# Transformer block: differential attention, short convolution and gated feed-forward layer

A Trainium2 kernel in Tile, and a series of changes to it. Each change is traced through the code, then its result is given.

The kernel runs one block over 512 tokens of width 2048: a norm, input projections, attention and a short convolution, an output projection, and a gated feed-forward layer. ScalarE and VectorE split most fp32 matmul operands into a high and a low part, and TensorE sums three products per pair in PSUM; many of the projections use a scheme of seven products per quartet of weight blocks. Work is written as Python generators: a list of jobs goes forward while side generators such as `heads` and `stage` are stepped beside it. Operands pass through `ring_all`, a buffer of four quarters used in turn, and through pools whose tags have one, two or four slots. The framework derives the semaphores from overlapping accesses, and `tc.issue_after` adds some pure ordering edges.

## The inputs

The reference program's inputs, by name, type and shape:

~~~text
x: float32 [1, 512, 2048]
w_in: float32 [1, 2048, 6144]
w_out: float32 [1, 2048, 2048]
lambda_q1: float32 [1, 64]
lambda_k1: float32 [1, 64]
lambda_q2: float32 [1, 64]
lambda_k2: float32 [1, 64]
subln_gain: float32 [1, 128]
conv_w: float32 [1, 3, 1024]
conv_norm_gain: float32 [1, 1024]
rel_bias: float32 [32, 8]
w_gate: float32 [1, 2048, 5632]
w_up: float32 [1, 2048, 5632]
w_down: float32 [1, 5632, 2048]
norm_mix_pre: float32 [1, 2048]
norm_mix_post: float32 [1, 2048]
norm_ffn_pre: float32 [1, 2048]
norm_ffn_post: float32 [1, 2048]
~~~

## The kernel

This version passes the check below. Parts that the changes do not touch are left out, as marked.

~~~python
import math
from contextlib import ExitStack
import numpy as np
import concourse.bass as bass
import concourse.tile as tile
from concourse import mybir
from concourse._compat import with_exitstack
from concourse.masks import make_identity
F32 = mybir.dt.float32
F32R = mybir.dt.float32r
AF = mybir.ActivationFunctionType
ALU = mybir.AluOpType
PSUM = bass.MemoryType.PSUM
DRAM = bass.MemoryType.DRAM
P = 128
D = 2048
S = 512
NT = S // P
KC = D // P
A = 1024
NH = 8
HD = 128
QK = 64
FF = 5632
NB = 32
MAX_DISTANCE = 128
VL = 640
EPS = 1e-6
SUB_EPS = 1e-5
NP = 20
PLACES = ("post", "pre", "spare", "x0", "x1", "x2", "x3", "x4", "x5")
LAMBDA_INIT = 0.8 - 0.6 * math.exp(-0.3 * 0)
SCALE = QK**-0.5
MASKED = -3.0e38
# ... lines 35 to 46 left out
def trunk(ctx: ExitStack, tc: tile.TileContext, a, out):
    nc = tc.nc
    w_in, w_out, w_gate, w_up, w_down = (a[n][0] for n in ("w_in", "w_out", "w_gate", "w_up", "w_down"))
    x = a["x"][0]
    out = out[0]
    const = ctx.enter_context(tc.tile_pool(name="const", bufs=1))
    small = ctx.enter_context(tc.tile_pool(name="small", bufs=4))
    wp = ctx.enter_context(tc.tile_pool(name="wp", bufs=2))
    dram = ctx.enter_context(tc.tile_pool(name="dram", bufs=1, space=DRAM))
    ps = ctx.enter_context(tc.tile_pool(name="ps", bufs=4, space=PSUM))
    def mm_bank(name):
        return ps.tile([P, 512], F32, tag="mm", name=name)
    def aux_bank(name):
        return ps.tile([P, 512], F32, tag="aux", name=name)
    high = ctx.enter_context(tc.tile_pool(name="high", bufs=1, side="right"))
    acts = high.tile([P, 2 * NT * KC * P + 144], F32R, name="acts")
    act_hi, act_lo, ffn_hi, ffn_lo = (
        acts[:, o : o + NT * KC * P].rearrange("p (t k n) -> p t k n", k=KC, n=P)
        for o in (16, 144 + NT * KC * P, 0, 128 + NT * KC * P)
    )
    ring = [1]
    ring_all = high.tile([P, 4 * D + 256], F32R, name="ring_all")
    def ring_tile(n, m, shift=0):
        i = ring[0] = (ring[0] + 1) % 4
        return ring_all[:, D * i + 128 * (i // 2) + shift :][:, : n * m].rearrange("p (n m) -> p n m", n=n)
    ident = const.tile([P, P], F32, name="ident")
    make_identity(nc, ident)
    ones = const.tile([P, P], F32, name="ones")
    nc.gpsimd.memset(ones, 1.0)
    mhalf = const.tile([P, 4], F32, name="mhalf")
    nc.gpsimd.memset(mhalf, -0.5)
    def split(hi, lo, src):
        first = nc.scalar.copy(hi, src)
        second = nc.vector.tensor_tensor(out=lo, in0=src, in1=hi.bitcast(F32), op=ALU.subtract)
        return first.ins, second.ins
    def rsqrt_mean(ss, n, width, eps, name):
        v = small.tile([P, n], F32, tag=f"v{n}", name=f"v_{name}")
        nc.vector.tensor_scalar(out=v, in0=ss, scalar1=1.0 / width, scalar2=eps, op0=ALU.mult, op1=ALU.add)
        r = small.tile([P, n], F32, tag=f"r{n}", name=f"r_{name}")
        nc.gpsimd.tensor_tensor(out=r, in0=v, in1=mhalf[:, :n], op=ALU.pow)
        return r
    def load_raw(src, n, m, name):
        raw = wp.tile([P, n, m], F32, tag="raw", name=f"raw_{name}")
        nc.sync.dma_start(raw, src.rearrange("(n p) m -> p n m", p=P))
        return raw
    def ring_parts(raw, n, m):
        hi = ring_tile(n, m)
        lo = ring_tile(n, m)
        split(hi, lo, raw)
        return hi, lo
    def load_chunk(src, n, m, name, parts=None):
        raw = load_raw(src, n, m, name)
        if parts is None:
            return ring_parts(raw, n, m)
        hi, lo = parts(name)
        split(hi, lo, raw)
        return hi, lo
    def mm3_steps(o, lhi, llo, rhi, rlo, start, stop, shared=False):
        kw = {"skip_group_check": True} if shared else {}
        yield nc.tensor.matmul(o, lhsT=lhi, rhs=rhi, start=start, stop=False, **kw).ins
        yield nc.tensor.matmul(o, lhsT=lhi, rhs=rlo, start=False, stop=False, **kw).ins
        yield nc.tensor.matmul(o, lhsT=llo, rhs=rhi, start=False, stop=stop, **kw).ins
    def mm3(*args, **kw):
        for _ in mm3_steps(*args, **kw):
            pass
    def to_act(t, xn, k4, name):
# ... lines 113 to 121 left out
        )
    def scale_rows(xn, xt, r, gB, k4):
        cs = slice(k4 * 512, (k4 + 1) * 512)
        nc.vector.scalar_tensor_tensor(
# ... lines 126 to 129 left out
    done_ = object()
    def add_job(specs, go, ahead=1):
        jobs.append((specs, go, ahead))
    def side_step():
# ... lines 134 to 152 left out
    start = tc.tile_pool(name="start", bufs=1)
    with start as sp:
        xts, vch, early = [], [], []
        gB = sp.tile([P, D], F32, tag="gain", name="g_norm_mix_pre")
        def load_x(t):
            xt = sp.tile([P, D], F32, tag="x", bufs=NT, name=f"x_{t}")
            for c in range(2 if t == 0 else 1):
                cs = slice(c * 1024, (c + 1) * 1024) if t == 0 else slice(0, D)
                nc.sync.dma_start(xt[:, cs], x[t * P : (t + 1) * P, cs])
            xts.append(xt)
        def load_gain(c):
            cs = slice(c * 1024, (c + 1) * 1024)
            nc.sync.dma_start(gB[:, cs], a["norm_mix_pre"][0:1, cs].broadcast_to([P, 1024]))
        def part(n):
            def parts(name):
                return (
                    sp.tile([P, 4, 512], F32R, tag=f"hi{n}", name=f"hi_{name}"),
                    sp.tile([P, 4, 512], F32R, tag=f"lo{n}", name=f"lo_{name}"),
                )
            return parts
        def v_spec(cg, q4):
            c0 = 2 * A + cg * 512
            return w_in[q4 * 512 : (q4 + 1) * 512, c0 : c0 + 512], 4, 512, f"v{cg}_{q4}"
        vb = [mm_bank(f"pv_0_{t}") for t in range(NT)]
        def v_part(t, q4):
            for k in range(4):
                kc = 4 * q4 + k
                mm3(vb[t], act_hi[:, t, kc, :], act_lo[:, t, kc, :], vch[q4][0][:, k, :], vch[q4][1][:, k, :], kc == 0, kc == KC - 1)
        def first_norm(t):
            xn = sp.tile([P, D], F32, tag="xn", bufs=2, name=f"xn_{t}")
            ss = small.tile([P, 2], F32, tag="ss2", name=f"ss_{t}")
            for c in range(2):
                cs = slice(c * 1024, (c + 1) * 1024)
                with tc.issue_after(made_w[0] if t == 1 else made_act[t - 1][0]) if t else ExitStack():
                    nc.scalar.activation(xn[:, cs], xts[t][:, cs], AF.Square, accum_out=ss[:, c : c + 1])
            nc.vector.tensor_add(ss[:, 0:1], ss[:, 0:1], ss[:, 1:2])
            r = rsqrt_mean(ss[:, 0:1], 1, D, EPS, f"pre{t}")
            for k4 in range(4):
                scale_rows(xn, xts[t], r, gB, k4)
                moved, made_act[t] = to_act(t, xn, k4, f"pre{t}")
                if t == 0:
                    constants(4 if k4 == 3 else 1, moved)
        made_act, made_w = {}, []
        def constants(n, after=None):
            b = aux_bank("warm")
            with tc.issue_after(after) if after else ExitStack():
                for _ in range(n):
                    nc.tensor.matmul(b[:, :P], lhsT=ones, rhs=ident, start=True, stop=True)
        def v_load(q4):
            if q4 >= 2:
                vch.append(load_chunk(*v_spec(0, q4), part(q4)))
                return
            raw = load_raw(*v_spec(0, q4))
            vch.append((ring_tile(4, 512), ring_tile(4, 512)))
            for k in range(4):
                with tc.issue_after(made_act[0][0]), tc.issue_after(made_act[0][1]):
                    made_w[:] = split(*(x_[:, k, :] for x_ in vch[q4]), raw[:, k, :])
        def bias_rows():
            oh = sp.tile([NB, VL], F32, tag="oh", name="oh")
            nc.sync.dma_start(oh, a["bucket_rows"])
            rb = sp.tile([NB, NH], F32, tag="rb", name="rb")
            nc.sync.dma_start(rb, a["rel_bias"])
            vec = sp.tile([NH, VL], F32, tag="vec", name="vec")
            for i in range(2):
                b = aux_bank(f"pvec_{i}")
                nc.tensor.matmul(b[:NH, : VL // 2], lhsT=rb, rhs=oh[:, i * (VL // 2) : (i + 1) * (VL // 2)], start=True, stop=True)
                nc.vector.tensor_copy(vec[:, i * (VL // 2) : (i + 1) * (VL // 2)], b[:NH, : VL // 2])
            d1 = dram.tile([NH, VL], F32, name="d1")
            nc.scalar.dma_start(d1, vec)
            d2 = dram.tile([P, NH, VL], F32, name="d2")
            nc.scalar.dma_start(d2, bass.AP(d1.tensor, d1.offset, [[0, P], [VL, NH], [1, VL]]))
            return d2
        load_x(0)
        load_gain(0)
        load_gain(1)
        constants(26)
        first_norm(0)
        v_load(0)
        v_part(0, 0)
        v_load(1)
        load_x(1)
        v_part(0, 1)
# ... lines 235 to 244 left out
        for t in range(2, NT):
# ... lines 246 to 248 left out
            for q4 in range(4):
                v_part(t, q4)
                if t == NT - 1 and q4 < 2:
                    early.append(load_chunk(*v_spec(1, q4)))
    wino = ExitStack()
    wn = wino.enter_context(tc.tile_pool(name="wino", bufs=1))
    t_all = wn.tile([P, 8 * D + 16], F32R, name="t_all")
    odd_raw = [wn.tile([P, D], F32, name=f"odd{i}") for i in range(2)]
    lamv = wn.tile([P, 4, QK], F32, name="lamv")
    for i, n in enumerate(("lambda_q1", "lambda_k1", "lambda_q2", "lambda_k2")):
        nc.sync.dma_start(lamv[:, i, :], a[n][0:1, :].broadcast_to([P, QK]))
    lamd = const.tile([P, 2], F32, name="lamd")
    for i in range(2):
        nc.vector.tensor_tensor_reduce(
            out=lamv[:, 2 * i, :], in0=lamv[:, 2 * i, :], in1=lamv[:, 2 * i + 1, :], scale=1.0, scalar=0.0,
            op0=ALU.mult, op1=ALU.add, accum_out=lamd[:, i : i + 1],
        )
    lame = const.tile([P, 2], F32, name="lame")
    nc.scalar.activation(lame, lamd, AF.Exp)
    nlam = const.tile([P, 1], F32, name="nlam")
    nc.vector.tensor_sub(nlam, lame[:, 1:2], lame[:, 0:1])
    nc.vector.tensor_scalar_add(nlam, nlam, -LAMBDA_INIT)
    gsub = const.tile([P, 1], F32, name="gsub")
    nc.sync.dma_start(gsub, a["subln_gain"].rearrange("o e -> e o"))
    nc.vector.tensor_scalar_mul(gsub, gsub, 1.0 - LAMBDA_INIT)
    gcv = const.tile([P, 8], F32, name="gcv")
    cw = const.tile([P, 3, 8], F32, name="cw")
    with nc.allow_non_contiguous_dma(reason="a few small vectors"):
        nc.sync.dma_start(gcv, a["conv_norm_gain"][0].rearrange("(j p) -> p j", p=P))
        for i in range(3):
            nc.sync.dma_start(cw[:, i, :], a["conv_w"][0, i].rearrange("(j p) -> p j", p=P))
    vd = dram.tile([P, NT, A], F32, name="vd")
    qkd = dram.tile([P, NH, 2, S], F32, name="qkd")
    def evacuate(cg, t, bank):
        if t % 2 == 0:
            tmp["v"] = wn.tile([P, 2, 512], F32, tag="r", bufs=2, name=f"r_v{cg}_{t}")
        nc.scalar.copy(tmp["v"][:, t % 2, :], bank)
        if t % 2:
            nc.sync.dma_start(vd[:, t - 1 : t + 1, cg * 512 : (cg + 1) * 512], tmp["v"])
    tmp = {}
    for t in range(NT):
        evacuate(0, t, vb[t])
    at = ctx.enter_context(ExitStack())
    ap_ = aT = cT = v_sb = sqacc = klos = None
    def open_attn(_):
        nonlocal ap_, aT, cT, v_sb, sqacc, klos
        wino.close()
        ap_ = at.enter_context(tc.tile_pool(name="attn", bufs=1))
        v_sb = ap_.tile([P, NT, A], F32, name="v_sb")
        aT = ap_.tile([P, NH, S], F32, name="aT")
        cT = ap_.tile([P, 8, S], F32, name="cT")
        sqacc = ap_.tile([P, S], F32, name="sqacc")
        klos = [ap_.tile([P, 2, S], F32R, name=f"klo{i}") for i in range(2)]
        for t in klos:
            nc.gpsimd.memset(t.bitcast(F32), 0.0)
        return
        yield
    def load_attn(_):
        load_qk(0)
        nc.sync.dma_start(v_sb, vd)
        nc.sync.dma_start(cT[:, 0:2, :], yd)
        side.append(heads(range(NH)))
        return
        yield
    def job_v(cg, q4, banks):
        def go(ch):
            (hi, lo), = ch
            for t in range(NT):
                if q4 == 0:
                    banks.append(mm_bank(f"pv_{cg}_{t}"))
                for k in range(4):
                    kc = 4 * q4 + k
                    mm3(banks[t], act_hi[:, t, kc, :], act_lo[:, t, kc, :], hi[:, k, :], lo[:, k, :], kc == 0, kc == KC - 1)
                if q4 == 3:
                    evacuate(cg, t, banks[t])
                    if t < 2:
                        load_qk_raw(0, t)
                    else:
                        prepare_qk(t - 2)
                yield
        add_job([v_spec(cg, q4)], go, ahead=1 if q4 < 3 else 0)
    def col_spec(w, c0, half, name):
        return w[half * 1024 : (half + 1) * 1024, c0 : c0 + 256], 8, 256, f"{name}_{half}"
    def job_cols(w, c0, name, done, finer=False):
        banks = []
        def part(half):
            def go(ch):
                (hi, lo), = ch
                for j in range(2):
                    if half == 0:
                        banks.append(mm_bank(f"pc_{name}_{j}"))
                    for k in range(8):
                        kc = 8 * half + k
                        cs = slice(j * P, (j + 1) * P)
                        mm3(banks[j], hi[:, k, cs], lo[:, k, cs], act_hi[:, :, kc, :], act_lo[:, :, kc, :], kc == 0, kc == KC - 1)
                        if finer and k == 3:
                            yield
                    if half == 1:
                        done(j, banks[j])
                    yield
            return go
        for half in range(2):
            add_job([col_spec(w, c0, half, name)], part(half))
    T_PLACE = {5: 0, 7: 1, 6: 2, 4: 3}
    COLS_QK = [(n % 2) * A + (n // 2) * 256 for n in range(8)] + [5 * A, 4 * A]
    LAST_QK, CLOSE_QK = len(COLS_QK) - 1, (1, 4)
    order_qk = [
        (q, i) for q in range(LAST_QK + 1) for i in ((1, 2, 5, 7, 6, 3, 4) if q in CLOSE_QK else (1, 5, 7, 2, 6, 3, 4))
    ]
    raws_qk, operands_qk = {}, {}
    def t_part(i, part):
        return t_all[:, 16 + (2 * T_PLACE[i] + part) * D :][:, :D].rearrange("p (t k n) -> p t k n", t=2, n=P)
    def t_sums():
        for tau in range(2):
            a_, b_, c_, d_ = (odd_raw[j // 2][:, 1024 * (j % 2) :][:, :1024] for j in range(4))
            def whole(o, t, half):
                h_, l_ = (x_[:, t, 8 * half : 8 * half + 8, :].rearrange("p k n -> p (k n)").bitcast(F32) for x_ in (act_hi, act_lo))
                nc.vector.tensor_add(o, h_, l_)
            def keep(i, src):
                split(*(t_part(i, part)[:, tau].rearrange("p k n -> p (k n)") for part in range(2)), src)
            whole(a_, 2 + tau, 0)
            whole(b_, tau, 0)
            nc.vector.tensor_sub(b_, a_, b_)
            keep(5, b_)
            yield
            whole(c_, 2 + tau, 1)
            nc.vector.tensor_sub(a_, c_, a_)
            keep(7, a_)
            yield
            nc.vector.tensor_sub(b_, c_, b_)
            keep(6, b_)
            yield
            whole(d_, tau, 1)
            nc.vector.tensor_sub(d_, d_, b_)
            keep(4, d_)
            yield
    def load_qk_raw(q, half):
        if half == 0:
            if q % 2 == 0:
                raws_qk[q] = [wp.tile([P, 8, 256], F32, tag="raw", name=f"raw_qk{q}_{i}") for i in range(2)]
# ... lines 389 to 394 left out
    def combine_qk(q, s):
        (p11, p21), (p12, p22) = ((r[:, :, :P], r[:, :, P:]) for r in raws_qk[q])
        if s == 1:
            tmp["s1"] = wn.tile([P, 8, P], F32, tag="s1", name=f"s1_{q}")
# ... lines 399 to 405 left out
    def prepare_qk(n):
        if n >= len(order_qk):
            return
        q, i = order_qk[n]
        if n == 0:
            combine_qk(0, 1)
        if i in (7, 6, 3):
            combine_qk(q, {7: 3, 6: 2, 3: 4}[i])
        (p11, p21), (p12, p22) = ((r[:, :, :P], r[:, :, P:]) for r in raws_qk[q])
        src = {1: p11, 2: p12, 3: p12, 4: p22, 5: tmp["s1"], 6: p21, 7: p21}[i]
        w = ring_tile(16, P, 16).rearrange("p (a k) m -> p a k m", a=2)
        split(w[:, 0], w[:, 1], src)
        operands_qk[n] = w
        if i == 4 and q < LAST_QK - 1:
            for half in range(2):
                load_qk_raw(q + 2, half)
    def moving_qk(i, part):
        if i in T_PLACE:
            return t_part(i, part)
# ... lines 425 to 440 left out
    yd = dram.tile([P, 2, S], F32, name="yd")
    def short_conv(u, y):
        nc.vector.tensor_mul(u, u, y)
        for n in range(2):
            nc.vector.tensor_scalar_mul(y[:, n, :], u[:, n, :], cw[:, 2, n : n + 1])
            for i in (1, 0):
                k = 2 - i
                nc.vector.scalar_tensor_tensor(
                    out=y[:, n, k:], in0=u[:, n, : S - k], scalar=cw[:, i, n : n + 1], in1=y[:, n, k:], op0=ALU.mult, op1=ALU.add
                )
        nc.sync.dma_start(yd, y)
    def project(_):
# ... lines 453 to 455 left out
        for n, (q, i) in enumerate(order_qk):
# ... lines 457 to 459 left out
            if i == 1:
                st["q1"] = wn.tile([P, 256], F32, tag="q1", bufs=2, name=f"q1_{q}")
                nc.scalar.copy(st["q1"], st["a"][:, :256])
            if i == 7:
                r = st["r", q] = wn.tile([P, 1024], F32, tag="r", bufs=2, name=f"r_{q}")
                q57 = wn.tile([P, 512], F32, tag="q57", name=f"q57_{q}")
                nc.scalar.copy(q57, st["b"])
                nc.vector.tensor_add(r[:, 768:], q57[:, :256], q57[:, 256:])
            if i == 6:
                u = st["u"] = wn.tile([P, 256], F32, tag="u", bufs=2, name=f"u_{q}")
                nc.vector.tensor_add(u, st["a"][:, 256:], st["q1"])
                nc.vector.tensor_add(r[:, 768:], r[:, 768:], u)
                nc.scalar.copy(r[:, :256], st["a"][:, :256])
            if i == 4:
                mid = r[:, 256:768].rearrange("p (h n) -> p h n", h=2)
                b = st["b"].rearrange("p (h n) -> p h n", h=2)
                nc.vector.tensor_tensor(out=mid, in0=b, in1=st["u"][:, None, :].broadcast_to([P, 2, 256]), op=ALU.add)
                if q < 8:
                    h = 2 * (q // 2)
                    nc.sync.dma_start(qkd[:, h : h + 2, q % 2, :], r.rearrange("p (h n) -> p h n", h=2))
            if i == 3 and q < LAST_QK:
                combine_qk(q + 1, 1)
            while ready < n + 4:
                prepare_qk(ready)
                ready += 1
            if (q, i) == (LAST_QK, 1):
                raw_h = [load_raw(*col_spec(w_in, 5 * A + 256, half, "h1")) for half in range(2)]
            if q == LAST_QK and i in (6, 4):
                name = f"h1_{(6, 4).index(i)}"
                preloaded[name] = ring_parts(raw_h.pop(0), 8, 256)
        short_conv(*(st["r", q].rearrange("p (h n) -> p h n", h=2) for q in (8, 9)))
    qk = {}
    def load_qk(h):
        if h < NH:
            nc.sync.dma_start(aT[:, 6:8, :], qkd[:, h])
    halves = ((slice(0, QK), slice(QK, P)), (slice(QK, P), slice(0, QK)))
    def prepare_head(h):
        q = ap_.tile([P, 2, S], F32R, tag="q", bufs=2, name=f"q_{h}")
        k = ap_.tile([P, 2, S], F32R, tag="k", bufs=2, name=f"k_{h}")
# ... lines 499 to 509 left out
        load_qk(h + 1)
    def heads(hs):
        at_ = [(h, qt) for h in hs for qt in range(NT)]
        st = {}
        prepare_head(0)
        yield
        for i in range(len(at_) + 4):
            if i < len(at_):
                scores(*at_[i], st)
            if 2 <= i <= len(at_) + 1:
                values(*at_[i - 2], st)
            if 1 <= i <= len(at_):
                weights(*at_[i - 1], st)
            if 4 <= i and at_[i - 4][1] == NT - 1:
                head_out(at_[i - 4][0], st)
            if i < len(at_) and at_[i][1] == 1 and at_[i][0] < NH - 1:
                prepare_head(at_[i][0] + 1)
            yield
    def scores(h, qt, st):
        if qt == 0:
            bt = ap_.tile([P, S], F32, tag="bt", bufs=2, name=f"bt_{h}")
# ... lines 531 to 535 left out
            v = ap_.tile([P, NT, 2, HD], F32R, tag="v", bufs=2, name=f"v_{h}")
# ... lines 537 to 546 left out
        e = ap_.tile([P, 2, (384, S)[qt % 2]], F32, tag=f"e{qt % 2}", name=f"e_{h}_{qt}")
        mx = small.tile([P, 2], F32, tag="mx", name=f"mx_{h}_{qt}")
        sm = small.tile([P, 2], F32, tag="sm", name=f"sm_{h}_{qt}")
# ... lines 550 to 559 left out
        rs = small.tile([P, 2], F32, tag="rs", name=f"rs_{h}_{qt}")
# ... lines 561 to 567 left out
    def weights(h, qt, st):
# ... lines 569 to 574 left out
        whi, wlo = (
            ap_.tile([P, (384, S)[qt % 2]], F32R, tag=f"w{i}{qt % 2}", name=f"w{i}_{h}_{qt}") for i in ("hi", "lo")
# ... lines 577 to 579 left out
    def values(h, qt, st):
# ... lines 581 to 593 left out
        sq = ap_.tile([P, HD], F32, tag="sq", name=f"sq_{h}")
        ssa = small.tile([P, NT], F32, tag="ssa", name=f"ssa_{h}")
        for t in range(NT):
            nc.scalar.activation(sq, an[:, t, :], AF.Square, accum_out=ssa[:, t : t + 1])
        r = rsqrt_mean(ssa, NT, HD, SUB_EPS, f"sub{h}")
        nc.vector.tensor_tensor(out=an, in0=an, in1=r[:, :, None].broadcast_to([P, NT, HD]), op=ALU.mult)
    def head_out(h, st):
        an = st.pop(("an", h))
        pt = aux_bank(f"pta_{h}")
        for t in range(NT):
            nc.tensor.transpose(pt[:, t * P : (t + 1) * P], an[:, t, :], ident)
        nc.scalar.activation(aT[:, h, :], pt, AF.Copy, scale=gsub)
    held = {}
    def done_h(j, b):
        t = ap_.tile([P, S + 2], F32, tag="hs", bufs=2, name=f"hs_{j}")
        nc.gpsimd.memset(t[:, 0:2], 0.0)
        nc.scalar.copy(t[:, 2:], b)
        held[j] = t
    def done_c(jj):
        def done(j, b):
            u = held.pop(j)
            nc.vector.tensor_mul(u[:, 2:], b, u[:, 2:])
            n = 2 * jj + j
            y = cT[:, n, :]
            nc.vector.tensor_scalar_mul(y, u[:, 2 : S + 2], cw[:, 2, n : n + 1])
            for i in (1, 0):
                nc.vector.scalar_tensor_tensor(
                    out=y, in0=u[:, i : S + i], scalar=cw[:, i, n : n + 1], in1=y, op0=ALU.mult, op1=ALU.add
                )
        return done
    def done_b(jj):
        def done(j, b):
            n = 2 * jj + j
            y = cT[:, n, :]
            nc.vector.tensor_mul(y, b, y)
            if n == 0:
                nc.scalar.activation(sqacc, y, AF.Square)
            else:
                sq = ap_.tile([P, S], F32, tag="hs", bufs=2, name=f"sq_{n}")
                nc.scalar.activation(sq, y, AF.Square)
                nc.vector.tensor_add(sqacc, sqacc, sq)
        return done
    banks = []
    for q4 in range(4):
        job_v(1, q4, banks)
    side.append(t_sums())
    add_job([], project, ahead=0)
    add_job([], open_attn, ahead=0)
    for p in range(1, 4):
        job_cols(w_in, 5 * A + p * 256, f"h{p}", done_h)
        if p == 1:
            add_job([], load_attn)
            job_cols(w_in, 3 * A, "b0", done_b(0), finer=True)
        job_cols(w_in, 4 * A + p * 256, f"c{p}", done_c(p))
        job_cols(w_in, 3 * A + p * 256, f"b{p}", done_b(p), finer=p == 1)
    def as_tokens(t):
        return t.rearrange("p (t n) -> p t n", n=P)
    def conv_norm():
        yield
        p4 = aux_bank("p4")
        for t in range(NT):
            nc.tensor.matmul(p4[:, t : t + 1], lhsT=sqacc[:, t * P : (t + 1) * P], rhs=ones[:, 0:1], start=True, stop=True)
        rc = rsqrt_mean(p4[:, :NT], NT, 1024, EPS, "conv")
        dg = ap_.tile([P, NT, P], F32, tag="hs", bufs=2, name="dg")
        for t in range(NT):
            nc.vector.tensor_scalar_mul(dg[:, t, :], ident, rc[:, t : t + 1])
        yield
        yield
        prc = aux_bank("prc")
        nc.tensor.matmul(prc, lhsT=ones, rhs=dg.rearrange("p t n -> p (t n)"), start=True, stop=True)
        for k in range(8):
            nc.vector.scalar_tensor_tensor(
                out=cT[:, k, :], in0=prc, scalar=gcv[:, k : k + 1], in1=cT[:, k, :], op0=ALU.mult, op1=ALU.mult
            )
            split(act_hi[:, :, 8 + k, :], act_lo[:, :, 8 + k, :], as_tokens(cT[:, k, :]))
        at.close()
        yield
    def to_mix(_):
# ... lines 672 to 677 left out
        yield
    add_job([], to_mix)
    late = {}
    ss4 = [small.tile([P, 4], F32, tag="ss4", name=f"ss4_{t}") for t in range(NT)]
    x1d = dram.tile([NT, P, D], F32, name="x1d")
    hx = dram.tile([2, P, 7, 2, NP, P], F32, name="hx")
    hl = dram.tile([2, P, 4, S], F32, name="hl")
    HEAD = 4
    STAGED = [(0, i) for i in (1, 5, 2, 7, 6, 3, 4)] + [(q, i) for q in range(1, HEAD) for i in (1, 2)]
    stg = dram.tile([len(STAGED), P, D], F32, name="stg")
    def place(tag, dtype=F32, shape=(P, D)):
        count = late["count"] = late.get("count", 0) + 1
        name = f"{tag}_{count}"
        return late["mp" if tag[0] == "m" else "fp"].tile(list(shape), dtype, tag=tag, bufs=1, name=name)
    mids = ctx.enter_context(ExitStack())
    def open_ffn(_):
        late["fp"] = ctx.enter_context(tc.tile_pool(name="ffn", bufs=1))
        for n in PLACES:
            place(n)
        late["fp"].tile([P, 512], F32, tag="qd", bufs=1, name="qd")
        late["mp"] = mids.enter_context(tc.tile_pool(name="mids", bufs=1))
        late["mix"] = [place(f"m{t}") for t in range(NT)]
        late["post"], late["pre"] = place("post"), place("pre")
        for n in ("post", "pre"):
            w = a["norm_mix_post" if n == "post" else "norm_ffn_pre"]
            nc.sync.dma_start(late[n], w[0:1, :].broadcast_to([P, D]))
        side.append(stage())
        return
        yield
    def two_parts(n):
        return lambda *_: tuple(place(f"x{n + i}", F32R, (P, 4, 512)) for i in range(2))
    def evac_mix(cg, t, b):
        m = late["mix"][t][:, cg * 512 : (cg + 1) * 512]
        nc.scalar.activation(m, b, AF.Square, accum_out=ss4[t][:, cg : cg + 1])
        nc.vector.tensor_mul(m, b, late["post"][:, cg * 512 : (cg + 1) * 512])
    def x_half(t, half):
        return late["mix"][t][:, half * 1024 : (half + 1) * 1024]
    def act_half(t, half):
        return tuple(x_[:, t, 8 * half : 8 * half + 8, :].rearrange("p k n -> p (k n)") for x_ in (ffn_hi, ffn_lo))
    def t_half(n, tau):
# ... lines 718 to 720 left out
    def t1(tau):
        nc.vector.tensor_sub(x_half(tau, 0), x_half(2 + tau, 0), x_half(tau, 0))
        split(*act_half(2 + tau, 0), x_half(tau, 0))
    def t3(tau):
        nc.vector.tensor_sub(x_half(2 + tau, 0), x_half(2 + tau, 1), x_half(2 + tau, 0))
        split(*t_half(3, tau), x_half(2 + tau, 0))
    def t2(tau):
        nc.vector.tensor_sub(x_half(tau, 0), x_half(2 + tau, 1), x_half(tau, 0))
        split(*t_half(2, tau), x_half(tau, 0))
    def t4(tau):
        nc.vector.tensor_sub(x_half(tau, 1), x_half(tau, 1), x_half(tau, 0))
        split(*t_half(4, tau), x_half(tau, 1))
# ... lines 733 to 741 left out
    def residual_in(t):
        late["x", t] = place(f"x{4 + t % 2}")
        nc.sync.dma_start(late["x", t], x[t * P : (t + 1) * P, :])
    def residual(t):
        macc, xt = late["mix"][t], late["x", t]
        ss = small.tile([P, 1], F32, tag="ss1", name=f"ssm_{t}")
        nc.vector.reduce_sum(ss, ss4[t], axis=mybir.AxisListType.X)
        r = rsqrt_mean(ss, 1, D, EPS, f"mix{t}")
        sx = small.tile([P, 4], F32, tag="ss4b", name=f"ssx_{t}")
# ... lines 751 to 755 left out
        ss2 = small.tile([P, 1], F32, tag="ss1", name=f"ssn_{t}")
# ... lines 757 to 777 left out
        if t == 3:
# ... lines 779 to 787 left out
            yield
    def out_spec(cg, q4, parts=None):
        return w_out[q4 * 512 : (q4 + 1) * 512, cg * 512 : (cg + 1) * 512], 4, 512, f"o{cg}_{q4}", parts
    def out_part(b, t, q4, hi, lo, first, last_):
# ... lines 792 to 795 left out
        def go(ch):
            for t in range(NT):
                if q4 == 0:
                    banks.append(mm_bank(f"po_{cg}_{t}"))
                out_part(banks[t], t, q4, *ch[0], q4 == 0, q4 == 3)
                if q4 == 3:
                    evac_mix(cg, t, banks[t])
                yield
        add_job([out_spec(cg, q4)], go, ahead=2 if (cg, q4) == (2, 3) else 1)
    def out_last(ch):
        for t in range(2):
            residual_in(t)
        for t in range(NT):
# ... lines 809 to 812 left out
            for q4 in range(4):
# ... lines 814 to 817 left out
                if q4 == 3:
                    evac_mix(3, t, b)
                    side.append(residual(t))
                yield
    for cg in range(3):
        banks = []
        for q4 in range(4):
            job_out(cg, q4, banks)
            if (cg, q4) == (0, 2):
                add_job([], open_ffn)
    add_job([out_spec(3, q4, {1: two_parts(0), 2: two_parts(2)}.get(q4)) for q4 in range(4)], out_last, ahead=0)
    NC = FF // 256
    quartets = [(n // 2, n % 2) for n in range(2 * NC)]
    order = [(q, i) for p in (0, 2) for i in (1, 2) for q in (p, p + 1)]
    CLOSE, CLOSE_D = (5, 7, 12, 24), (2,)
    PLAIN, NEAR, NEAR_D = (1, 5, 7, 2, 6, 3, 4), (1, 2, 5, 7, 6, 3, 4), (1, 5, 3, 7, 2, 6, 4)
    order += [
        (q, i)
        for q in range(2 * NC)
        for i in ((5, 7, 3, 6, 4) if q == 0 else (5, 7, 6, 3, 4) if q < HEAD else NEAR if q in CLOSE else PLAIN)
    ]
    order[-3:-1] = order[-2:-4:-1]
    raws, heads_raw, operands, psq, slots, begun, made = {}, {}, {}, {}, {}, {}, {}
    def slot(kind):
        tag, first, width, count = {
            "sg": ("m0", 0, 1024, 2), "s1": ("m1", 0, 1024, 1), "q1": ("m1", 1024, 256, 2), "u": ("m1", 1536, 256, 2),
            "q57": ("m2", 0, 512, 2), "r": ("m2", 1024, 1024, 1),
        }[kind]
        if ("tmp", tag) not in late:
            late["tmp", tag] = place(tag)
        k = slots[kind] = slots.get(kind, -1) + 1
        o = first + (k % count) * width
        return late["tmp", tag][:, o : o + width]
    def quartet_cols(q, n=256):
        c, up = quartets[q]
        return (w_up if up else w_gate)[:, c * 256 : c * 256 + n].rearrange("(k p) m -> p k m", p=P)
    def load_quartet(q):
        if q % 2 == 0:
            r = [wp.tile([P, 8, 256], F32, tag="raw", name=f"raw_q{q}_{i}") for i in range(2)]
# ... lines 857 to 861 left out
    def load_head(q, tag):
        heads_raw[q] = place(tag, F32, (P, 16, P))
        nc.sync.dma_start(heads_raw[q], quartet_cols(q, 128))
# ... lines 865 to 885 left out
    def combine(q, s):
        (p11, p21), (p12, p22) = ((r[:, :, :P], r[:, :, P:]) for r in raws[q])
        if s == 1:
            t = slot("s1") if q else place("spare")[:, :1024]
            tmp["s1"] = t.rearrange("p (k m) -> p k m", k=8)
            nc.vector.tensor_add(tmp["s1"], p21, p22)
        elif s == 3:
            nc.vector.tensor_sub(p21, p11, p21)
        elif s == 2:
            nc.vector.tensor_sub(p21, p22, p21)
        else:
            nc.vector.tensor_sub(p12, p12, p21)
# ... lines 898 to 902 left out
    def prepare(n):
        if n >= len(order):
            return prepare_down(n - len(order))
        q, i = order[n]
        if (q, i) in STAGED:
            if n < 2 or (q, i) in ((0, 7), (0, 6)):
                w = wp.tile([P, 16, P], F32R, tag="raw", name=f"w_{q}_{i}")
            elif n == 2:
                w = place("spare", F32R, (P, 16, P))
            else:
                w = ring_tile(16, P)
            nc.sync.dma_start(w.rearrange("p k m -> p (k m)").bitcast(F32), stg[STAGED.index((q, i))])
            operands[n] = w.rearrange("p (a k) m -> p a k m", a=2)
        else:
            src = source(q, i)
            if i == 7 and q >= HEAD:
                combine(q, 3)
            if i == (3 if q == last_q else 6):
                combine(q, 2)
            if i == 3:
                combine(q, 4)
            w = ring_tile(16, P).rearrange("p (a k) m -> p a k m", a=2)
            made[q, i] = split(w[:, 0], w[:, 1], src)
            operands[n] = w
        if i == 4:
            if q < last_q - 1:
                load_quartet(q + 2)
            elif q == last_q - 1:
                for j in (0, 1):
                    load_block(0, j)
                load_block(0, 2)
            else:
                load_block(0, 3)
    def in_tiles(x_):
        return x_.rearrange("p (t k n) -> p t k n", t=2, n=P)
    def moving(i, part, k):
        x_ = (ffn_hi, ffn_lo)[part]
        if i in (1, 2):
# ... lines 941 to 943 left out
        return in_tiles(late[{6: 2, 7: 3, 4: 4}[i]][part])[:, :, k, :]
    def steps_of(n):
        q, i = order[n]
        pq = psq.setdefault(q, {})
# ... lines 948 to 953 left out
        bank, half = {1: "a0", 2: "a1" if q < HEAD else "a0", 5: "b0", 7: "b1", 3: "b0", 4: "b1", 6: "d1"}[i]
        o = pq[bank][:, 256 * int(half) :][:, :256]
        w = operands.pop(n)
        for k in range(8):
            first = k == 0 and (i in (1, 5) or (i == 6 and q < HEAD))
            yield from mm3_steps(o, w[:, 0, k, :], w[:, 1, k, :], moving(i, 0, k), moving(i, 1, k), first, k == 7, True)
    def in_turn(steps, n, later, count):
        if later:
            early = steps(later)
            for _ in range(count):
                last = next(early)
        mine, after = begun.pop((steps, n), (None, last if later else None))
        with tc.issue_after(after) if after else ExitStack():
            all_ = list(mine or steps(n))
        if later:
            begun[steps, later] = early, all_[0]
    def product(n):
        q, i = order[n]
        close, count = (i == 2 and q in CLOSE), 4
        if (q, i) == (0, 3):
            close, count = True, 7
        in_turn(steps_of, n, n + 1 if close else None, count)
    def gather(n):
        q, i = order[n]
        early, (c, up), pq = q < HEAD, quartets[q], psq[q]
        if i == (5 if early else 1):
            tmp["q1", q] = slot("q1")
            copy = nc.scalar.copy(tmp["q1", q], pq["a"][:, :256])
            if q in CLOSE and ("silu", q - 1) in tmp:
                with tc.issue_after(copy.ins):
                    tmp.pop(("silu", q - 1))()
        if i == 7:
            tmp["r", q] = slot("r") if up else slot("sg")
            if not up:
                tmp["sg", c] = tmp["r", q]
            q57 = tmp["q57", q] = slot("q57")
            nc.scalar.copy(q57, pq["b"])
            nc.vector.tensor_add(tmp["r", q][:, 768:], q57[:, :256], q57[:, 256:])
        if i == 6:
            u = tmp["u", q] = slot("u")
            nc.vector.tensor_add(u, pq["d"][:, 256:], tmp["q1", q])
            nc.vector.tensor_add(tmp["r", q][:, 768:], tmp["r", q][:, 768:], u)
            if early:
                nc.vector.tensor_add(tmp["r", q][:, :256], pq["a"][:, 256:], tmp["q1", q])
            else:
                nc.scalar.copy(tmp["r", q][:, :256], pq["a"][:, :256])
        if i != 4:
            return
        u, r = tmp["u", q], tmp["r", q]
        mid = r[:, 256:768].rearrange("p (h n) -> p h n", h=2)
        b = pq["b"].rearrange("p (h n) -> p h n", h=2)
        nc.vector.tensor_tensor(out=mid, in0=b, in1=u[:, None, :].broadcast_to([P, 2, 256]), op=ALU.add)
        if not up:
            silu = lambda: nc.scalar.activation(r, r, AF.Silu)
            if q + 1 in CLOSE:
                tmp["silu", q] = silu
            else:
                silu()
    BLOCK = {1: 0, 7: 1, 2: 2, 4: 3, 5: 4, 6: 5, 3: 6}
# ... lines 1013 to 1046 left out
    FIRST = (0, 7, 14, NP)
    HALVES = ((0, 4), (4, 7))
# ... lines 1049 to 1054 left out
    def pairs(g, hf):
        n = FIRST[g + 1] - FIRST[g]
        return range(HALVES[hf][0], min(HALVES[hf][1], n)) if n == 7 else range(3 * hf, 3 * hf + 3)
    def load_block(s, j):
# ... lines 1059 to 1061 left out
        if j in (1, 2):
            t = wp.tile([P, 8, 256], F32, tag="raw", name=f"raw_b{s}_{j}")
# ... lines 1064 to 1143 left out
    def gather_down(n):
# ... lines 1145 to 1148 left out
        if "f" not in late:
            mids.close()
            late["sums"] = ctx.enter_context(tc.tile_pool(name="sums", bufs=1))
            late["f"] = late["sums"].tile([P, NT, D], F32, name="f")
# ... lines 1153 to 1156 left out
        )
        def onto(f, x_, first=False):
            if first:
                nc.scalar.copy(f, x_)
            else:
                nc.vector.tensor_add(f, f, x_)
        bank = lambda i: two(pd[s, i])
        if i == 1:
            tmp["qd"] = late["fp"].tile([P, 512], F32, tag="qd", bufs=1, name=f"qd_{s}")
# ... lines 1166 to 1183 left out
    def ffn(_):
# ... lines 1185 to 1187 left out
        for n, (q, i) in enumerate(order):
            product(n)
            yield
            gather(n)
            if n == 4:
                load_quartet(1)
            if q + 1 < HEAD and i in (6, 3):
                combine(q + 1, {6: 1, 3: 3}[i] if q else {3: 1, 6: 3}[i])
            elif q < last_q and i == 3:
                with tc.issue_after(made[q, 3][1]) if q == HEAD else ExitStack():
                    combine(q + 1, 1)
            while ready < n + (5 if ready < ng and order[ready] in STAGED else 4):
                prepare(ready)
                ready += 1
            if i == 7 and q > 0:
                finish(q - 1)
            if i == 6 and q > 0:
                store_h(q - 1)
            if q == last_q:
# ... lines 1207 to 1232 left out
    def tail_loads(i, hf):
# ... lines 1234 to 1239 left out
        if i in (7, 3):
            cg = 0 if i == 7 else 1
            tmp["tail", cg] = tail_raw(cg, wp.tile([P, 4, 512], F32, tag="raw", name=f"raw_t{cg}"))
# ... lines 1243 to 1254 left out
    def down_last(_):
        for t in range(NT):
# ... lines 1257 to 1262 left out
            ssf = small.tile([P, n], F32, tag=f"ss{n}", name=f"ssf_{t}")
            for at_, (cg, c0, w_) in enumerate(pieces):
# ... lines 1265 to 1275 left out
                if at_ == n - 1:
                    ss = small.tile([P, 1], F32, tag="ss1", name=f"ssl_{t}")
                    v = small.tile([P, 1], F32, tag="v1", name=f"v_fin{t}")
                    nc.vector.reduce_sum(ss, ssf, axis=mybir.AxisListType.X)
                    mean = nc.vector.tensor_scalar(out=v, in0=ss, scalar1=1.0 / D, scalar2=EPS, op0=ALU.mult, op1=ALU.add)
                    r = small.tile([P, 1], F32, tag="r1", name=f"r_fin{t}")
                    nc.gpsimd.tensor_tensor(out=r, in0=v, in1=mhalf[:, :1], op=ALU.pow)
                with tc.issue_after(mean.ins) if (t, at_) == (NT - 1, n - 1) else ExitStack():
                    nc.vector.tensor_mul(m, m, late["gfin"][:, cs])
                if c0 + w_ == 512:
                    yield
            for c in range(4):
                cs = slice(c * 512, (c + 1) * 512)
                nc.vector.scalar_tensor_tensor(
                    out=xt[:, cs], in0=late["f"][:, t, cs], scalar=r, in1=xt[:, cs], op0=ALU.mult, op1=ALU.add
                )
                (nc.scalar if c % 2 else nc.sync).dma_start(out[t * P : (t + 1) * P, cs], xt[:, cs])
    add_job([], ffn, ahead=0)
    add_job([], down_last, ahead=0)
    preloaded = {}
    run_jobs(early)
_INS = [
    "x", "w_in", "w_out", "lambda_q1", "lambda_k1", "lambda_q2", "lambda_k2", "subln_gain", "conv_w",
    "conv_norm_gain", "rel_bias", "w_gate", "w_up", "w_down", "norm_mix_pre", "norm_mix_post",
    "norm_ffn_pre", "norm_ffn_post",
]
def kernel(**inputs):
    import concourse.bacc as bacc
    from concourse.bass_utils import run_bass_kernel_spmd
    nc = bacc.Bacc("TRN2", target_bir_lowering=False, num_devices=1, dynamic_dma_scratch_size=1024)
    arrays = {f"in_{n}": np.ascontiguousarray(inputs[n]) for n in _INS}
    arrays["in_bucket_rows"] = bucket_rows()
    args = {
        n[3:]: nc.dram_tensor(n, v.shape, mybir.dt.from_np(v.dtype), kind="ExternalInput").ap()
        for n, v in arrays.items()
    }
    out = nc.dram_tensor("out", (1, S, D), F32, kind="ExternalOutput").ap()
# ... lines 1313 to 1317 left out
~~~

## The check

Each version is built for the chip and then run in the instruction-level simulator with its race detector on. The run must end, and the outputs must be finite and agree with the reference within bounds. A version can fail by a data race (a PSUM bank conflict among them), a semaphore race, a deadlock, NaN or inf, wrong values, a read of memory that it has not written, or a refusal by the build. The simulator fills memory that was never written with NaN and refuses most reads of bytes that still belong to an earlier tile. Tile gives a tile its slot at its first write; tiles of one tag take their slots in the order in which the code first writes them, while other ready work may be reordered; a deadlock over slots is found when the kernel is built.

## Change 1, to the kernel above

~~~diff
--- before.py
+++ after.py
@@ -252,7 +252,8 @@
                     early.append(load_chunk(*v_spec(1, q4)))
     wino = ExitStack()
     wn = wino.enter_context(tc.tile_pool(name="wino", bufs=1))
-    t_all = wn.tile([P, 8 * D + 16], F32R, name="t_all")
+    tmp = {"v": wn.tile([P, 2, 512], F32, tag="r", bufs=2, name="r_v0_0")}
+    t_all = wn.tile([P, 8 * D + 112], F32R, name="t_all")
     odd_raw = [wn.tile([P, D], F32, name=f"odd{i}") for i in range(2)]
     lamv = wn.tile([P, 4, QK], F32, name="lamv")
     for i, n in enumerate(("lambda_q1", "lambda_k1", "lambda_q2", "lambda_k2")):
@@ -280,12 +281,11 @@
     vd = dram.tile([P, NT, A], F32, name="vd")
     qkd = dram.tile([P, NH, 2, S], F32, name="qkd")
     def evacuate(cg, t, bank):
-        if t % 2 == 0:
+        if t % 2 == 0 and (cg, t) != (0, 0):
             tmp["v"] = wn.tile([P, 2, 512], F32, tag="r", bufs=2, name=f"r_v{cg}_{t}")
         nc.scalar.copy(tmp["v"][:, t % 2, :], bank)
         if t % 2:
             nc.sync.dma_start(vd[:, t - 1 : t + 1, cg * 512 : (cg + 1) * 512], tmp["v"])
-    tmp = {}
     for t in range(NT):
         evacuate(0, t, vb[t])
     at = ctx.enter_context(ExitStack())
@@ -301,13 +301,9 @@
         klos = [ap_.tile([P, 2, S], F32R, name=f"klo{i}") for i in range(2)]
         for t in klos:
             nc.gpsimd.memset(t.bitcast(F32), 0.0)
-        return
-        yield
-    def load_attn(_):
         load_qk(0)
         nc.sync.dma_start(v_sb, vd)
         nc.sync.dma_start(cT[:, 0:2, :], yd)
-        side.append(heads(range(NH)))
         return
         yield
     def job_v(cg, q4, banks):
@@ -329,7 +325,7 @@
         add_job([v_spec(cg, q4)], go, ahead=1 if q4 < 3 else 0)
     def col_spec(w, c0, half, name):
         return w[half * 1024 : (half + 1) * 1024, c0 : c0 + 256], 8, 256, f"{name}_{half}"
-    def job_cols(w, c0, name, done, finer=False):
+    def job_cols(w, c0, name, done):
         banks = []
         def part(half):
             def go(ch):
@@ -341,8 +337,6 @@
                         kc = 8 * half + k
                         cs = slice(j * P, (j + 1) * P)
                         mm3(banks[j], hi[:, k, cs], lo[:, k, cs], act_hi[:, :, kc, :], act_lo[:, :, kc, :], kc == 0, kc == KC - 1)
-                        if finer and k == 3:
-                            yield
                     if half == 1:
                         done(j, banks[j])
                     yield
@@ -357,7 +351,7 @@
     ]
     raws_qk, operands_qk = {}, {}
     def t_part(i, part):
-        return t_all[:, 16 + (2 * T_PLACE[i] + part) * D :][:, :D].rearrange("p (t k n) -> p t k n", t=2, n=P)
+        return t_all[:, 112 + (2 * T_PLACE[i] + part) * D :][:, :D].rearrange("p (t k n) -> p t k n", t=2, n=P)
     def t_sums():
         for tau in range(2):
             a_, b_, c_, d_ = (odd_raw[j // 2][:, 1024 * (j % 2) :][:, :1024] for j in range(4))
@@ -605,6 +599,9 @@
         nc.scalar.activation(aT[:, h, :], pt, AF.Copy, scale=gsub)
     held = {}
     def done_h(j, b):
+        if "begun" not in held:
+            held["begun"] = True
+            side.append(heads(range(NH)))
         t = ap_.tile([P, S + 2], F32, tag="hs", bufs=2, name=f"hs_{j}")
         nc.gpsimd.memset(t[:, 0:2], 0.0)
         nc.scalar.copy(t[:, 2:], b)
@@ -642,10 +639,9 @@
     for p in range(1, 4):
         job_cols(w_in, 5 * A + p * 256, f"h{p}", done_h)
         if p == 1:
-            add_job([], load_attn)
-            job_cols(w_in, 3 * A, "b0", done_b(0), finer=True)
+            job_cols(w_in, 3 * A, "b0", done_b(0))
         job_cols(w_in, 4 * A + p * 256, f"c{p}", done_c(p))
-        job_cols(w_in, 3 * A + p * 256, f"b{p}", done_b(p), finer=p == 1)
+        job_cols(w_in, 3 * A + p * 256, f"b{p}", done_b(p))
     def as_tokens(t):
         return t.rearrange("p (t n) -> p t n", n=P)
     def conv_norm():
@@ -1194,7 +1190,7 @@
             if q + 1 < HEAD and i in (6, 3):
                 combine(q + 1, {6: 1, 3: 3}[i] if q else {3: 1, 6: 3}[i])
             elif q < last_q and i == 3:
-                with tc.issue_after(made[q, 3][1]) if q == HEAD else ExitStack():
+                with tc.issue_after(made[q, 3][1]) if q in (HEAD - 1, HEAD) else ExitStack():
                     combine(q + 1, 1)
             while ready < n + (5 if ready < ng and order[ready] in STAGED else 4):
                 prepare(ready)
@@ -1286,9 +1282,12 @@
                     yield
             for c in range(4):
                 cs = slice(c * 512, (c + 1) * 512)
-                nc.vector.scalar_tensor_tensor(
-                    out=xt[:, cs], in0=late["f"][:, t, cs], scalar=r, in1=xt[:, cs], op0=ALU.mult, op1=ALU.add
-                )
+                m = late["f"][:, t, cs]
+                if (t, c) == (NT - 1, 2):
+                    nc.scalar.activation(m, m, AF.Copy, scale=r)
+                    nc.gpsimd.tensor_tensor(out=xt[:, cs], in0=m, in1=xt[:, cs], op=ALU.add)
+                else:
+                    nc.vector.scalar_tensor_tensor(out=xt[:, cs], in0=m, scalar=r, in1=xt[:, cs], op0=ALU.mult, op1=ALU.add)
                 (nc.scalar if c % 2 else nc.sync).dma_start(out[t * P : (t + 1) * P, cs], xt[:, cs])
     add_job([], ffn, ahead=0)
     add_job([], down_last, ahead=0)
~~~

The change gives the first `r` tile of `wino` an earlier call, pads `t_all`, moves the attention loads into `open_attn`, starts `heads` from the first `done_h`, drops the `finer` yields, adds an ordering edge, and splits one output quarter between ScalarE and GPSIMD. Two things are to be checked: whether `heads` starts only after `open_attn` has issued its loads, and whether `made[q, 3]` exists at `q == HEAD - 1`.

`open_attn` binds `ap_`, allocates `v_sb`, `aT` and `cT`, and then issues `load_qk(0)` and the loads from `vd` and `yd`, with no `yield` in between. The job `h1` is added after it. The first `done_h` runs in that job and takes `ap_.tile(...)`, which needs `ap_` bound, so `side.append(heads(range(NH)))` comes after the three loads. `project`, which ends by filling `yd`, is added before `open_attn`. The reads in `heads` are traced later and ordered behind the DMAs.

`HEAD` is 4, so at `q == 3` the test `q + 1 < HEAD` fails and the `elif` is reached. `STAGED` holds only products 1 and 2 of quartet 3, so `prepare` takes (3, 3) through its `else` and stores `made[3, 3]`. The `while` keeps `ready` at least at `n + 4`, so this happens iterations earlier. Entry 1 is a VectorE subtract, and `combine(4, 1)` is a later VectorE add: the edge points forward.

The last `t_part` view ends at 112 + 8 * 2048, the size of `t_all`. The GPSIMD add touches only SBUF.

Verdict: it passes the check.

Result: the version passed the check.

## Change 2, on top of change 1

~~~diff
--- before.py
+++ after.py
@@ -476,12 +476,11 @@
             while ready < n + 4:
                 prepare_qk(ready)
                 ready += 1
-            if (q, i) == (LAST_QK, 1):
-                raw_h = [load_raw(*col_spec(w_in, 5 * A + 256, half, "h1")) for half in range(2)]
-            if q == LAST_QK and i in (6, 4):
-                name = f"h1_{(6, 4).index(i)}"
+            if (q, i) == (7, 1):
+                raw_h = [load_raw(*col_spec(w_in, 3 * A + 2 * A, half, "h0")) for half in range(2)]
+            if q == 7 and i in (6, 4):
+                name = f"h0_{(6, 4).index(i)}"
                 preloaded[name] = ring_parts(raw_h.pop(0), 8, 256)
-        short_conv(*(st["r", q].rearrange("p (h n) -> p h n", h=2) for q in (8, 9)))
     qk = {}
     def load_qk(h):
         if h < NH:
@@ -599,9 +598,6 @@
         nc.scalar.activation(aT[:, h, :], pt, AF.Copy, scale=gsub)
     held = {}
     def done_h(j, b):
-        if "begun" not in held:
-            held["begun"] = True
-            side.append(heads(range(NH)))
         t = ap_.tile([P, S + 2], F32, tag="hs", bufs=2, name=f"hs_{j}")
         nc.gpsimd.memset(t[:, 0:2], 0.0)
         nc.scalar.copy(t[:, 2:], b)
~~~

The change moves the preload in `project` to quartet 7 with columns from `5 * A` and names beginning `h0`, removes the call of `short_conv`, and removes the lines in `done_h` that append `heads` to `side`. Two things are to be checked: whether `yd` is written before `open_attn` loads it into `cT`, and whether `heads` is still run so that `aT` receives every head's output.

The call of `short_conv`, which stores into `yd`, is gone, so `open_attn` loads DRAM that nothing wrote. `heads` is appended nowhere else, so `head_out` never fills `aT`. Both faults need a run; slots are settled at the build.

Tag `raw` of `wp` has two slots. `prepare_qk(48)`, (6, 4), runs at n = 45 and loads quartet 8 into both. At n = 49, (7, 1), `load_raw` asks for the first `h0` tile, while quartet 8 is prepared as 56 to 62.

At n = 53 `ring_parts` puts that tile's high part into the next ring quarter. The ring starts at 1, and 57 single quarters besides pairs make this quarter odd. At n = 55 `prepare_qk(58)`, (8, 7), takes the quarter before it with shift 16, so its last 16 columns overlap the high part. Its split reads `p21` in quartet 8's first tile and must follow the high part's write, which needs the `h0` load, which needs a slot. The second tile is held by `prepare_qk(61)`, (8, 3), which reads `p12` and writes the high part's own quarter. The circle closes.

Verdict: it deadlocks.

Result: the version deadlocked.

~~~text
DeadlockException: Deadlock detected!
Tile raw_h0_0_2316 (needed by I-2317, InstDMACopy from kernel.py::90) is waiting for a slot of tag 'raw' of pool 'wp' (bufs=2); all of that tag's slots are held by raw_qk8_0_2196, raw_qk8_1_2197.
If the tiles on a line above must be live at the same time, raise bufs= for their tag or give some of them another tag.
  line 1308, in kernel: with tile.TileContext(nc) as tc:
~~~

## Change 3, on top of change 1

~~~diff
--- before.py
+++ after.py
@@ -52,6 +52,7 @@
     const = ctx.enter_context(tc.tile_pool(name="const", bufs=1))
     small = ctx.enter_context(tc.tile_pool(name="small", bufs=4))
     wp = ctx.enter_context(tc.tile_pool(name="wp", bufs=2))
+    wp.tile([P, 96], F32, tag="pad", bufs=1, name="pad_w")
     dram = ctx.enter_context(tc.tile_pool(name="dram", bufs=1, space=DRAM))
     ps = ctx.enter_context(tc.tile_pool(name="ps", bufs=4, space=PSUM))
     def mm_bank(name):
@@ -65,7 +66,7 @@
         for o in (16, 144 + NT * KC * P, 0, 128 + NT * KC * P)
     )
     ring = [1]
-    ring_all = high.tile([P, 4 * D + 256], F32R, name="ring_all")
+    ring_all = high.tile([P, 4 * D + 144], F32R, name="ring_all")
     def ring_tile(n, m, shift=0):
         i = ring[0] = (ring[0] + 1) % 4
         return ring_all[:, D * i + 128 * (i // 2) + shift :][:, : n * m].rearrange("p (n m) -> p n m", n=n)
@@ -253,7 +254,7 @@
     wino = ExitStack()
     wn = wino.enter_context(tc.tile_pool(name="wino", bufs=1))
     tmp = {"v": wn.tile([P, 2, 512], F32, tag="r", bufs=2, name="r_v0_0")}
-    t_all = wn.tile([P, 8 * D + 112], F32R, name="t_all")
+    t_all = wn.tile([P, 8 * D], F32R, name="t_all")
     odd_raw = [wn.tile([P, D], F32, name=f"odd{i}") for i in range(2)]
     lamv = wn.tile([P, 4, QK], F32, name="lamv")
     for i, n in enumerate(("lambda_q1", "lambda_k1", "lambda_q2", "lambda_k2")):
@@ -351,7 +352,7 @@
     ]
     raws_qk, operands_qk = {}, {}
     def t_part(i, part):
-        return t_all[:, 112 + (2 * T_PLACE[i] + part) * D :][:, :D].rearrange("p (t k n) -> p t k n", t=2, n=P)
+        return t_all[:, (2 * T_PLACE[i] + part) * D :][:, :D].rearrange("p (t k n) -> p t k n", t=2, n=P)
     def t_sums():
         for tau in range(2):
             a_, b_, c_, d_ = (odd_raw[j // 2][:, 1024 * (j % 2) :][:, :1024] for j in range(4))
@@ -688,6 +689,7 @@
     mids = ctx.enter_context(ExitStack())
     def open_ffn(_):
         late["fp"] = ctx.enter_context(tc.tile_pool(name="ffn", bufs=1))
+        late["fp"].tile([P, 112], F32, tag="pad", bufs=1, name="pad_f")
         for n in PLACES:
             place(n)
         late["fp"].tile([P, 512], F32, tag="qd", bufs=1, name="qd")
@@ -965,10 +967,7 @@
             begun[steps, later] = early, all_[0]
     def product(n):
         q, i = order[n]
-        close, count = (i == 2 and q in CLOSE), 4
-        if (q, i) == (0, 3):
-            close, count = True, 7
-        in_turn(steps_of, n, n + 1 if close else None, count)
+        in_turn(steps_of, n, n + 1 if i == 2 and q in CLOSE else None, 4)
     def gather(n):
         q, i = order[n]
         early, (c, up), pq = q < HEAD, quartets[q], psq[q]
~~~

The change adds padding tiles to `wp` and `ffn`, trims `ring_all` and `t_all` along with the offset in `t_part`, and removes the early start of the product after (0, 3). Two things are to be checked: whether every view from `ring_tile` and `t_part` stays inside its smaller buffer, and whether product (0, 6) still issues all its matmuls once, from its first step, without an entry in `begun`.

A `ring_tile` view starts at `D * i + 128 * (i // 2) + shift` and spans at most 2048 columns. The furthest, quarter 3 with the shift of 16 from `prepare_qk`, runs from 6288 to 8336, and `4 * D + 144` is 8336. The eight `t_part` views start at 0 to 7 times 2048, and the last ends at 16384, which is `8 * D`. Both buffers are filled to the edge and not passed. The 112 columns that `ring_all` gives up equal the 112 of `pad_f`.

At (0, 3), n = 10, the test `i == 2 and q in CLOSE` is false, so `in_turn` gets `None` and starts nothing early. At n = 11, (0, 6), `begun.pop` returns its default `(None, None)`, and `list(mine or steps(n))` drains a fresh generator: 8 values of `k` by 3 matmuls, 24 in all, with one `operands.pop(n)`. The first has `start=True`, since `i == 6 and q < HEAD`, in half 1 of bank `d`.

The order still has (0, 3) before (0, 6), so `combine(1, 1)` reads `p21` before `combine(1, 3)` changes it.

Verdict: it passes the check.

Result: the version passed the check.

## Change 4, to the kernel above

~~~diff
--- before.py
+++ after.py
@@ -225,7 +225,9 @@
         load_x(0)
         load_gain(0)
         load_gain(1)
-        constants(26)
+        b = aux_bank("warm")
+        for _ in range(17):
+            nc.tensor.matmul(b[:, :P], lhsT=ones, rhs=ident, start=True, stop=True)
         first_norm(0)
         v_load(0)
         v_part(0, 0)
@@ -306,7 +308,6 @@
     def load_attn(_):
         load_qk(0)
         nc.sync.dma_start(v_sb, vd)
-        nc.sync.dma_start(cT[:, 0:2, :], yd)
         side.append(heads(range(NH)))
         return
         yield
~~~

The change replaces `constants(26)` with 17 inline matmuls into an `aux` bank and removes the DMA from `yd` into `cT[:, 0:2, :]` in `load_attn`. Two things are to be checked: whether the unread `warm` bank is released for the `aux` tiles that follow, and whether `cT[:, 0:2, :]` is written by some instruction before `done_b(0)` multiplies into it.

Tag `aux` has four slots. The 17 matmuls write `b[:, :P]` in one of them, from `ones` and `ident`, which are written further up, each with `start=True, stop=True`. A tile is released when all its accessors are done, and here these are the 17 matmuls alone, so a missing reader holds nothing. The slot comes back for the later banks.

`cT` is allocated in `open_attn`, in the pool `attn`, which opens after `wino.close()` has given back tiles such as `t_all`. `done_c(jj)` writes plane `2 * jj + j`, and the jobs `c1` to `c3` use `jj` from 1 to 3, so it fills planes 2 to 7. Planes 0 and 1 were filled only by the removed DMA; `short_conv` still stores into `yd`, but nothing loads it.

The job `b0` follows `load_attn` and calls `done_b(0)`. At `j = 0` its `nc.vector.tensor_mul(y, b, y)` reads `cT[:, 0, :]`, which no instruction has written and whose bytes still belong to a tile of `wino`, and the read is refused. A chip would multiply those stale values into the convolution branch.

Verdict: it reads memory that it has not written, or goes out of bounds.

Result: the version read memory that it had not written, or went out of bounds.

~~~text
RuntimeError: Attempt to read data for sbuf tensor cT_2894 (id: 129) accessed memory that's potentially conflicting with
  - t_all_546 (line 257, id: 45)
~~~

## Change 5, on top of change 3

~~~diff
--- before.py
+++ after.py
@@ -967,7 +967,10 @@
             begun[steps, later] = early, all_[0]
     def product(n):
         q, i = order[n]
-        in_turn(steps_of, n, n + 1 if i == 2 and q in CLOSE else None, 4)
+        close, count = (i == 2 and q in CLOSE), 4
+        if (q, i) == (0, 3):
+            close, count = True, 7
+        in_turn(steps_of, n, n + 1 if close else None, count)
     def gather(n):
         q, i = order[n]
         early, (c, up), pq = q < HEAD, quartets[q], psq[q]
~~~

The change makes `product` issue seven matmuls of the following product ahead of those of product (0, 3), while the existing early starts keep a count of four. Two things are to be checked: whether the operands and the PSUM bank of product (0, 6) are available when its first steps are issued, and whether its `start=True` matmul leaves the open sums of quartet 0 in other products intact.

In this order (0, 3) is n = 10 and (0, 6) is n = 11. (0, 6) is in `STAGED`, so the `while` prepares it once `11 < n + 5`, at n = 7. Its tile `w_0_6` shares the two `raw` slots with `w_0_7`, after products 0 and 1 have released theirs. Thus `operands[11]` exists when `next(early)` first runs. Its bank is `d`, while (0, 3) adds into `b`, which (0, 5) opened at n = 8. (0, 3) first writes no bank, so moving the start of `d` ahead of it reorders no first writes.

The seven steps are `k` 0 and 1 with three matmuls each and one of `k` 2. The generator is kept in `begun`, and `product(11)` drains the other 17 of 24. (0, 3) is issued after the seventh, and the rest of (0, 6) after the first matmul of (0, 3), so the edges form no circle.

The Trainium skill, "PSUM — Partial Sum Buffer", states that a first matmul clears the written-bits of its own 2 KiB bank only. Among quartet 0's products only (0, 6) uses `d`, so the sums in `a` and the open sums in `b` keep their bits.

Verdict: it passes the check.

Result: the version passed the check.
